# A change to a kernel

A Trainium2 kernel in raw Bass. Each change is traced through the code before it is run; then its result is given, and at the end why.

## The inputs

From the reference program:

~~~python
D_MODEL = 1024
BATCH = 1
SEQ = 256
DEPTH = 1
MIX_WIDTH = D_MODEL
HYENA_WIDTH = MIX_WIDTH // 2
HYENA_ORDER = 2
HYENA_GROUPS = 8
SHORT_CONV_WIDTH = 3
FILTER_EMB_DIM = 33
FILTER_BANDS = (FILTER_EMB_DIM - 1) // 2
FILTER_HIDDEN = 64
DECAY_TARGET = 1e-2
FAST_DECAY_PCT = 0.3
SLOW_DECAY_PCT = 1.5
ATTN_WIDTH = MIX_WIDTH - HYENA_WIDTH
ATTN_HEADS = 4
ATTN_HEAD_DIM = ATTN_WIDTH // (2 * ATTN_HEADS)
Q_BLOCK = 128
HYENA_COLS = (HYENA_ORDER + 1) * HYENA_WIDTH
IN_COLS = HYENA_COLS + 3 * ATTN_WIDTH
N_EXPERTS = 16
EC_CAPACITY_FACTOR = 2
EXPERT_FF = 2816
NORM_EPS = 1e-6
DEPTH_2 = 2
D_FF = 2816
PLE_DIM = 256
CONV_WIDTH = 3
CONV_CH = 512
S5_CH = 512
S5_GROUP = 16
S5_GROUPS = S5_CH // S5_GROUP
S5_STATE = 64
AB_IN = 3 * CONV_CH + S5_CH
N_HEADS = 8
HEAD_DIM = 128
N_KV_HEADS = 2
IDX_HEADS = 8
IDX_DIM = 64
TOPK_MAX = 256
C_SIZES = (N_HEADS * HEAD_DIM, N_KV_HEADS * HEAD_DIM, N_KV_HEADS * HEAD_DIM,
           IDX_HEADS * IDX_DIM, IDX_DIM, IDX_HEADS)
def setup_inputs(seed=0):
    out = dict(first_inputs(seed))
    for name, value in second_inputs(seed + 1).items():
        if name != "x":
            out[name + "_2"] = value
    return out
def setup_inputs(seed=0):
    import zlib
    import numpy as np
    out = dict(_drawn_inputs(seed))
    spreads = {}
    factors = {'filt_freq': 2.883,
     'hyena_norm_g': 3.883,
     'lambda_k1': 3.225,
     'lambda_k2': 2.883,
     'subln_g': 4.519,
     'ffn_norm_g': 4.702,
     'final_norm_g': 8.278,
     's5_lam_re_2': 64.0,
     's5_lam_im_2': 64.0,
     's5_log_dt_2': 64.0,
     's5_b_re_2': 64.0,
     's5_b_im_2': 64.0,
     's5_c_re_2': 64.0,
     's5_c_im_2': 64.0,
     's5_b_glu_2': 64.0,
     's5_w_glu_2': 2.764}
    for name, (base, spread) in spreads.items():
        noise = np.random.default_rng([zlib.crc32(name.encode()), seed]).standard_normal(out[name].shape)
        drawn = base * np.exp(spread * noise) if base else spread * noise
        out[name] = jnp.asarray(drawn.astype(out[name].dtype))
    for name, factor in factors.items():
        out[name] = (out[name] * factor).astype(out[name].dtype)
    return out
~~~

## The kernel

This version passes the check below. Parts that the changes do not touch are left out, as marked.

~~~python
import math
from contextlib import ExitStack
import numpy as np
import concourse.bass as bass
from concourse import mybir
F32 = mybir.dt.float32
F32R = mybir.dt.float32r
I32 = mybir.dt.int32
ALU = mybir.AluOpType
ACT = mybir.ActivationFunctionType
AX = mybir.AxisListType.X
P = 128
S = 256
ST = S // P
D = 1024
DK = D // P
EPS = 1e-6
# ... lines 18 to 23 left out
HEADS, DH = 4, 64
LAM_INIT = 0.8 - 0.6 * math.exp(0.0)
NE, CAP, FF = 16, 32, 2816
NG = 4
FG = FF // NG
# ... lines 29 to 35 left out
DOWN_UNITS = len(DOWN_TILES) * NG // DOWN_LOADS
# ... lines 37 to 42 left out
QH, HD, KVH, IH, ID = 8, 128, 2, 8, 64
TOPK = 64
C_IN = QH * HD + 2 * KVH * HD + IH * ID + ID + IH
SLOT = 3072
SLOTS = 8
WIDE_SLOT = 2 * FF
EXPERT_LOADS = DK + DOWN_LOADS
WIDE = 6
READY = 12
FIRST_WIDE = DK + 3
WIDE_USES = EXPERT_LOADS * NE
# ... lines 54 to 59 stand in the diff
NARROW = 5
S5_SLOTS = 6
S2 = S // 2
ARENA = 16256
NARROW_USES = FF // P + S5_SLOTS + 3
WORK = 12288
FIX = {}
_at = 0
for _n, _w in [("ident", P), ("ones", P), ("group_mean", P), ("mask_b", 2), ("seed1", P), ("seed2", P), ("slot_no", CAP),
# ... lines 69 to 76 left out
for _n, _w in [("ident", P), ("attn_g", DK), ("conv_w", 36), ("conv_b", 12), ("filt", 3), ("zT", S), ("w1", HID), ("w2", HID)]:
# ... lines 78 to 102 left out
class Ring:
    def __init__(self):
        self.marks = [0] * READY
        self.last = [-1] * READY
# ... lines 107 to 118 left out
    def landing(self, n, dmas=1):
# ... lines 120 to 123 left out
        self.last[s] = n
# ... lines 125 to 146 left out
def setup(nc, stack):
    k = Core()
    k.nc = nc
    base = -(-nc.sbuf_base // 32) * 32
# ... lines 151 to 153 left out
    k.early = place("early", EARLY_AT, [P, WIDE_SLOT], F32)
# ... lines 155 to 172 left out
    k.ps = stack.enter_context(nc.psum_tensor("ps", [P, 8, 512], F32))
# ... lines 174 to 178 left out
    k.h_splits = k.w_splits = k.w_highs = 0
    made = {}
    def sem(name):
        if name not in made:
            made[name] = stack.enter_context(nc.semaphore(name))
        return made[name]
    k.sem = sem
    k.vector_order, k.pool_order = InOrder(sem("vector_order")), InOrder(sem("pool_order"))
    k.slot_ready = [k.sem(f"slot_ready{i}") for i in range(READY)]
    k.ready = lambda n: k.slot_ready[Ring.slot_of(n)]
# ... lines 189 to 193 left out
    k.ident = fix(k, "ident")
# ... lines 195 to 204 left out
def wide_slot(k, n, first_one=False):
    if first_one and n in EARLY_LOADS:
        return k.early[:, 0:WIDE_SLOT]
    if first_one and n == ONCE_LOAD:
        return k.arena[:, HT0:HT0 + WIDE_SLOT]
    where, at = WIDE_AT[place_of(n if first_one else n + EXPERT_LOADS)]
    return {"ring": k.ring, "work": k.work}[where][:, at:at + WIDE_SLOT]
def area(core, at, width, /, **shape):
    return view(core.arena[:, R0 + at:R0 + at + width], **shape)
# ... lines 214 to 220 left out
def load_slots(k, sync, weights):
    for n, pairs in weights:
        if k.use.freed[n]:
            sync.wait_ge(k.slot_freed, k.use.freed[n])
        for dst, src in pairs:
            sync.dma_start(dst, src).then_inc(k.ready(n), 16)
# ... lines 227 to 233 left out
    step(vector.scalar_tensor_tensor(out=out, in0=n, scalar=-c1, in1=angle, op0=ALU.mult, op1=ALU.add))
    step(vector.scalar_tensor_tensor(out=out, in0=n, scalar=-c2, in1=out, op0=ALU.mult, op1=ALU.add))
    step(vector.scalar_tensor_tensor(out=out, in0=n, scalar=-c3, in1=out, op0=ALU.mult, op1=ALU.add))
# ... lines 237 to 251 left out
def prologue_buffers(k):
# ... lines 253 to 270 left out
    b.ident, b.attn_g, b.conv_w, b.conv_b, b.filt = (table(n) for n in ("ident", "attn_g", "conv_w", "conv_b", "filt"))
# ... lines 272 to 280 left out
    b.Y = work(k, 6144, 2048, m=FM)
# ... lines 282 to 285 left out
    three, four, five = (lambda at, w, n=n: k.ring[:, n * SLOT + at:n * SLOT + at + w] for n in (3, 4, 5))
# ... lines 287 to 294 left out
    b.sq = view(five(2048, 1024), n=2)
# ... lines 296 to 310 left out
def prologue(k, t, first_out):
    sem = k.sem
# ... lines 313 to 318 left out
    square_sum, root, normed, x_square = sem("ms_ready"), sem("ms_root"), sem("normed"), sem("x_square")
# ... lines 320 to 333 left out
    sq_put, ms_done, at_root, at_inverse = sem("sq_put"), sem("ms_done"), sem("at_root"), sem("at_inverse")
    k.h_splits, k.w_splits, k.w_highs = DK, W_IN_TILES, W_IN_TILES
# ... lines 336 to 349 left out
    scale = DH ** -0.5
# ... lines 351 to 360 left out
    def load(sync):
# ... lines 362 to 366 left out
        for n in range(1, DK - 2):
            sync.dma_start(slot(k, n), t["w_in_tiles"][n]).then_inc(k.ready(n), 16)
# ... lines 369 to 377 left out
        sync.dma_start(slot(k, DK - 1), t["w_in_tiles"][DK - 1]).then_inc(k.ready(DK - 1), 16)
        sync.wait_ge(convolved, 12)
        sync.dma_start(slot(k, DK - 2), t["w_in_tiles"][DK - 2]).then_inc(k.ready(DK - 2), 16)
    def tensor(pe):
# ... lines 382 to 477 left out
        def turn(h):
# ... lines 479 to 509 left out
        for bank in range(4):
# ... lines 511 to 563 left out
        for n in range(2):
            pe.wait_ge(sq_put, n + 1)
# ... lines 566 to 583 left out
        for n in range(first_out, first_out + 3):
            pe.wait_ge(k.ready(n), k.use.mark[n])
# ... lines 586 to 595 left out
    def scalar(act):
        def high(c):
            if c < 3:
                act.wait_ge(w_first_loaded[c], 16)
            elif c % 3 == 0:
                act.wait_ge(k.ready(c // 3), 16)
            act.activation(k.w_high[:, c % HIGHS], raw(c), ACT.Copy).then_inc(win_high, 1)
        def put(c):
# ... lines 604 to 607 left out
            else:
                act.activation(b.qk[:, c - 12, :], k.ps[:, c % 3, 0:S], ACT.Copy).then_inc(copied, 1)
        def put_values(i):
            act.wait_ge(column_done, COLUMNS + 1 + i)
            act.activation(b.v[:, i, :], k.ps[:, 6 + i, :], ACT.Copy).then_inc(copied, 1)
# ... lines 613 to 617 left out
        def sine(layer):
# ... lines 619 to 622 left out
            for ti in range(ST):
                arg = b.arg[ti * HID:(ti + 1) * HID, :]
                first = 1 if ti == 0 else 0
                for part in range(2):
                    act.activation(b.hid_pairs[0:HID, part, ti, :], arg, ACT.Sin)
                    last = act.activation(b.hid_pairs[HID:2 * HID, part, ti, first:], arg[:, first:], ACT.Sin,
                                          scale=1.0 if part == 0 else -1.0)
            last.then_inc(sin_done, 1)
        def put_z(o):
            for ti in range(ST):
                act.wait_ge(z_turned, ST * o + ti + 1)
                act.activation(b.zs[:, ti, :], k.ps[:, ti, :], ACT.Copy).then_inc(z_put, 1)
        def skipped(o, c):
            act.wait_ge(gated, HC * (o - 1) + c + 1) if o else act.wait_ge(convolved, 8 + c + 1)
            act.activation(b.zsk[:, c, :], z[:, c, :], ACT.Copy,
                           scale=fix(k, "skip")[:, 4 * o + c:4 * o + c + 1]).then_inc(skip_put, 1)
        def frequency(i):
            order, mm = i // (FM + 1), i % (FM + 1)
            if mm in (1, 3):
                act.wait_ge(freq_ready, i + 1)
                act.activation(b.K[:, order, mm, :], filter_bank(i), ACT.Copy).then_inc(freq_put, 1)
            if mm == FM:
                act.wait_ge(mixed_dve, 2 * order + 1)
                act.activation(b.Kn[:, order, :], b.K[:, order, 0, :], ACT.Copy).then_inc(freq_put, 1)
                act.wait_ge(freq_put, FREQ_PUTS * order + 3)
                act.activation(b.Kn[0:1, order, :], b.K[0:1, order, 1, :], ACT.Copy).then_inc(freq_put, 1)
# ... lines 649 to 652 left out
                act.activation(b.K[0:1, order, 3, :], filter_bank(i)[32:33, :], ACT.Copy).then_inc(freq_put, 1)
        def exponentials(h):
            act.wait_ge(score_put, h + 1)
            for n in range(4):
                act.activation(b.s[:, h % 2, n, :], b.s[:, h % 2, n, :], ACT.Exp, scale=-1.0,
                               bias=m[:, 8 + 4 * (h % 2) + n:9 + 4 * (h % 2) + n],
                               accum_out=m[:, 16 + 4 * (h % 2) + n:17 + 4 * (h % 2) + n]).then_inc(exp_done, 1)
        def turned(h):
            act.wait_ge(a_turned, h + 1)
            act.activation(b.aT[:, h % 2], k.ps[:, 6, :].rearrange("p (t s) -> p t s", t=ST), ACT.Copy).then_inc(aT_put, 1)
        def output(h):
            act.wait_ge(o_done, h + 1)
            act.activation(b.oT[:, h, :], k.ps[:, 7, 0:S], ACT.Copy).then_inc(o_put, 1)
        def square(c):
            act.wait_ge(gated, HC + c + 1)
            act.activation(b.tmp[:, c, :], z[:, c, :], ACT.Square).then_inc(hy_square, 1)
# ... lines 669 to 671 left out
        act.activation(b.xn[:, 0, :], k.x[:, 0, :], ACT.Square, accum_out=stat[:, 0:1]).then_inc(x_square, 1)
        act.wait_ge(square_sum, 1)
        act.activation(stat[:, 2:4], stat[:, 2:4], ACT.Sqrt).then_inc(root, 1)
        high(0)
        for i, kk in enumerate(KK_ORDER):
# ... lines 677 to 679 left out
            act.activation(k.hT_high[:, kk, :], x_bank(kk), ACT.Copy, scale=b.attn_g[:, kk:kk + 1]).then_inc(hT_high, 1)
# ... lines 681 to 719 left out
        for n in range(2):
            act.wait_ge(o_put, HEADS)
            act.activation(b.sq[:, n, :], b.oT[:, 2 * n:2 * n + 2, :], ACT.Square).then_inc(sq_put, 1)
# ... lines 723 to 725 left out
        act.activation(at_rms, k.ps[:, 6, 0:8], ACT.Sqrt, scale=1.0 / P, bias=eps).then_inc(at_root, 1)
# ... lines 727 to 729 left out
        act.activation(b.hy_m, k.ps[:, 5, 0:4 * HC], ACT.Sqrt, bias=eps).then_inc(at_root, 1)
    def vector(dve):
        step = k.vector_order.on(dve)
# ... lines 733 to 779 left out
        def real_part(o):
            dve.wait_ge(product_put, 8 * o + 8)
            dve.tensor_tensor(b.Y[:, 1, :], b.prods[1][:, 0, :], b.prods[1][:, 1, :], ALU.subtract).then_inc(mixed_dve, 1)
# ... lines 783 to 822 left out
        dve.tensor_scalar(stat[:, 2:4], stat[:, 0:2], 1.0 / D, EPS, ALU.mult, ALU.add).then_inc(square_sum, 1)
        layer_arg(0)
        dve.wait_ge(root, 1)
# ... lines 826 to 829 left out
        for i, kk in enumerate(KK_ORDER):
# ... lines 831 to 899 left out
    def gpsimd(pool):
        step = k.pool_order.on(pool)
# ... lines 902 to 905 left out
        for h in range(HEADS):
            pool.tensor_scalar(b.bias[:, h], b.dist, -slopes[h] / scale, None, ALU.mult).then_inc(bias_put, 1)
        for o in range(NORD):
# ... lines 909 to 912 left out
            pool.tensor_tensor(b.Y[:, 0, :], first[:, 0, :], first[:, 1, :], ALU.subtract).then_inc(mixed, 1)
            pool.wait_ge(product_put, 8 * o + 4)
            pool.tensor_tensor(b.Y[:, 2, :], first[:, 2, :], first[:, 3, :], ALU.add).then_inc(mixed, 1)
            pool.wait_ge(product_put, 8 * o + 6)
            pool.tensor_tensor(b.Y[:, 3, :], second[:, 2, :], second[:, 3, :], ALU.add).then_inc(mixed, 1)
    return load, Stage(tensor, scalar, vector, gpsimd)
def mixer_part(k, pe, first, t, chunks, done=None):
    for half in range(2):
        for kk in chunks:
# ... lines 922 to 927 left out
def mixer_out(k, first, mixT, seed=None, put=None):
    out_done = k.sem("out_done")
    def tensor(pe):
        for n in range(first, first + 3):
            pe.wait_ge(k.ready(n), k.use.mark[n])
# ... lines 933 to 943 left out
def routing(k, first_out):
    sem = k.sem
    out_done = sem("out_done")
    ms_ready, rt_root, r_ready, normed = sem("ms_ready"), sem("ms_root"), sem("rt_h_ready"), sem("normed")
# ... lines 948 to 951 left out
    router_loaded, h_high, h_split = sem("router_loaded"), sem("ffn_h_high"), sem("ffn_h_split")
    h_before = k.h_splits
    k.h_splits = h_before + ST
# ... lines 955 to 1007 left out
    def tensor(pe):
# ... lines 1009 to 1011 left out
        for t in range(ST):
            pe.wait_ge(normed, 2 + t + 1)
            for half in range(2):
                for j in range(4):
                    kk = 4 * half + j
                    last = pe.transpose(k.ps[:, 4 + 2 * t + half, j * P:(j + 1) * P], k.x[:, t, kk * P:(kk + 1) * P], k.ident)
# ... lines 1018 to 1026 left out
        for t in range(ST):
            last = pe.transpose(k.ps[:, 1, t * NE:(t + 1) * NE], logitT[0:NE, t * P:(t + 1) * P], k.ident[0:NE, 0:NE])
        last.then_inc(aff_turned, 1)
        keep_busy(k, pe, 7, 5)
        pe.wait_ge(aff_ready, 3)
        for t in range(ST):
            last = pe.transpose(k.ps[0:NE, 2, t * P:(t + 1) * P], aff[:, t, :], k.ident)
        last.then_inc(aff_turned, 1)
        keep_busy(k, pe, 7, 12)
        pe.wait_ge(slots_ready, 1)
        for t in range(ST):
            last = pe.transpose(k.ps[:, 3, t * NE:(t + 1) * NE], count[0:NE, t * P:(t + 1) * P], k.ident[0:NE, 0:NE])
        last.then_inc(slots_turned, 1)
        keep_busy(k, pe, 7, 1)
    def scalar(act):
        def put_turned(t):
            for half in range(2):
                act.wait_ge(hT_bank, 4 + 2 * t + half + 1)
                act.activation(k.hT[:, 4 * half:4 * half + 4, t * P:(t + 1) * P],
                               k.ps[:, 4 + 2 * t + half, :].rearrange("p (k s) -> p k s", k=4), ACT.Copy).then_inc(xT_put, 1)
        def scaled(t):
            act.activation(h[:, t, :], k.x[:, t, :], ACT.Copy, scale=m[:, 4 + t:5 + t]).then_inc(r_ready, 1)
            act.activation(h_parts[0][:, t, :], k.x[:, t, :], ACT.Copy, scale=m[:, 4 + t:5 + t]).then_inc(h_high, 1)
        put_turned(0)
        act.wait_ge(ms_ready, 2)
        act.activation(m[:, 2:4], m[:, 2:4], ACT.Sqrt).then_inc(rt_root, 1)
# ... lines 1053 to 1056 left out
        for t in range(ST):
            act.activation(aff[:, t, :], logit[:, t, :], ACT.Exp, bias=m[:, 6 + t:7 + t],
                           accum_out=m[:, 8 + t:9 + t]).then_inc(aff_exp, 1)
        scaled(1)
        for kk in range(DK):
            act.wait_ge(xin_done, kk + 1)
            act.activation(k.xfirst[:, kk, :], k.ps[:, 4 + kk % 4, 0:CAP], ACT.Copy,
                           scale=fix(k, "ffn_g")[:, kk:kk + 1]).then_inc(xin_put, 1)
    def put_gathered(act):
        for kk in range(DK):
            act.wait_ge(xin_done, DK + kk + 1)
            act.activation(k.xin[:, kk, :], k.ps[:, 4 + kk % 4, :], ACT.Copy,
                           scale=fix(k, "ffn_g")[:, kk:kk + 1]).then_inc(xin_put, 1)
    k.put_gathered = put_gathered
    def vector(dve):
        step = k.vector_order.on(dve)
# ... lines 1073 to 1087 left out
        dve.tensor_scalar(m[:, 2:4], m[:, 0:2], 1.0 / D, EPS, ALU.mult, ALU.add).then_inc(ms_ready, 1)
        dve.wait_ge(rt_root, 2)
        dve.reciprocal(m[:, 4:6], m[:, 2:4]).then_inc(r_ready, 1)
# ... lines 1091 to 1099 left out
        step(dve.reciprocal(m[:, 8:10], m[:, 8:10]))
# ... lines 1101 to 1103 left out
        for r in range(CAP // 8):
# ... lines 1105 to 1112 left out
        dve.tensor_tensor(pick[:, :, 0:CAP], slot_of[:, :, 0:1].to_broadcast([P, ST, CAP]),
                          fix(k, "slot_no").unsqueeze(1).to_broadcast([P, ST, CAP]), ALU.is_equal).then_inc(pick_ready, 1)
        for t in range(ST):
            dve.tensor_tensor(pick[:, t, CAP:].rearrange("p (e c) -> p e c", e=NE - 1),
                              slot_of[:, t, 1:].unsqueeze(2).to_broadcast([P, NE - 1, CAP]),
                              fix(k, "slot_no").unsqueeze(1).to_broadcast([P, NE - 1, CAP]),
                              ALU.is_equal).then_inc(pick_ready, 1)
        dve.wait_ge(pick_ready, 1 + ST)
        for t in range(ST):
            dve.tensor_tensor(pickw[:, t, :].rearrange("p (e c) -> p e c", e=NE),
                              pick[:, t, :].bitcast(F32).rearrange("p (e c) -> p e c", e=NE),
                              aff[:, t, :].unsqueeze(2).to_broadcast([P, NE, CAP]), ALU.mult).then_inc(weight_ready, 1)
# ... lines 1125 to 1130 left out
def experts(k, base, expert_w, final_norm_g, rates):
    nc = k.nc
    sem = k.sem
    x_ready, gate_up_done, silu_put, hidden_put = sem("ex_x_ready"), sem("gate_up_done"), sem("silu_put"), sem("hidden_put")
    turned, hidT_put, hidT_rest_put, down_done, y_put = sem("ex_turned"), sem("hidT_put"), sem("hidT_rest_put"), sem("down_done"), sem("y_put")
    xe = area(k, 7680, 256, k=DK)
    silu = area(k, 2048, FG)
    hidden = area(k, 2048 + FG, FG)
    hidT = area(k, 7936, (FT + 1) * P, m=FT + 1)
    k.final_g = area(k, 10880, DK)
# ... lines 1141 to 1146 stand in the diff
    for e in range(2, NE):
        for n in range(per):
            k.use.landing(base + per * e + n)
    for n in range(per - WIDE, per):
        where, at = WIDE_AT[place_of(EXPERT_LOADS + n)]
        if where == "ring":
            k.use.hold([c for c in range(SLOTS) if c * SLOT < at + WIDE_SLOT and at < (c + 1) * SLOT], base + per * (NE - 1) + n)
    k.use.hold([EARLY_READY], base + EARLY_LOADS[1])
# ... lines 1155 to 1161 stand in the diff
                    if n == 0:
                        sync.wait_ge(k.slot_freed, DK)
                    elif where == "work":
                        sync.wait_ge(mix_put, 2 + HC)
                    elif at >= 2 * WIDE_SLOT:
                        sync.wait_ge(mix_put, 2)
                    elif at == WIDE_SLOT:
                        sync.wait_ge(k.slot_freed, DK + 1)
                    else:
                        sync.wait_ge(k.slot_freed, DK + 3)
                elif first_one and n == ONCE_LOAD:
                    sync.wait_ge(sem("logits_done"), 1)
                elif first_one:
                    sync.wait_ge(k.slot_freed, base + n - WIDE - 1)
                elif second_one and n < 3:
                    sync.wait_ge(k.slot_freed, per + (base + n - WIDE - 1))
# ... lines 1178 to 1189 stand in the diff
        with pool.Fori(1, NE) as e:
            pool.wait_ge(gate_up_done, e + 1)
            pool.tensor_copy(xe, k.xin[:, :, bass.ds(e * CAP, CAP)]).then_inc(x_ready, 1)
    def tensor(pe):
        pe.sem_inc(gate_up_done, 1)
        def expert(e, last_one=False, first_one=False):
            if first_one:
# ... lines 1197 to 1200 left out
            if last_one:
                pe.wait_ge(y_put, NE)
                for n, bank in enumerate(EARLY_BANKS):
                    weighted_sum(k, pe, range(NG - 1), n // 2, n % 2, bank).then_inc(sem("sum_done"), 1)
            for kk in range(DK):
                if first_one:
# ... lines 1207 to 1209 left out
                pe.wait_ge(k.ready(base + kk) if first_one else k.ready(base + per + kk), landed(e, kk))
                weights = wide_slot(k, kk, first_one)
                for w in range(2):
                    for half in range(2):
                        for g in range(NG):
                            at = w * FF + g * FG + half * FH
                            last = pe.matmul(k.ps[32 * g:32 * g + CAP, 2 * w + half, 0:FH],
                                             k.xfirst[:, kk, :] if first_one else xe[:, kk, :], weights[:, at:at + FH],
# ... lines 1218 to 1221 left out
            if first_one:
# ... lines 1223 to 1226 left out
            for m in range(FT + 1):
                w = P if m < FT else FR
                last = pe.transpose(k.ps[0:w, 4 + m // 4, (m % 4) * P:(m % 4 + 1) * P], hidden[:, m * P:m * P + w], k.ident)
                if m == 0:
                    last.then_inc(k.slot_freed, 1)
            last = pe.transpose(k.ps[:, 5, 2 * P:3 * P], hidden[:, FG - P:FG], k.ident)
            last.then_inc(turned, 1)
            pe.wait_ge(hidT_put, e + 1)
            pe.wait_ge(hidT_rest_put, e + 1)
            pe.wait_ge(y_put, e + 1)
# ... lines 1237 to 1244 stand in the diff
                                     wide_slot(k, n, first_one)[:, unit * 256:(unit + 1) * 256],
                                     start=(i == 0), stop=(i == len(DOWN_TILES) - 1))
                if n < per - 1:
                    last.then_inc(k.slot_freed, 1)
            last.then_inc(down_done, 1)
            pe.drain().then_inc(k.slot_freed, 1)
        expert(0, first_one=True)
        with pe.Fori(1, NE - 1) as e:
            expert(e)
        expert(NE - 1, last_one=True)
    def scalar(act):
# ... lines 1256 to 1258 left out
        def gate(e):
            act.wait_ge(gate_up_done, e + 2)
            for half in range(2):
                act.activation(silu[:, half * FH:(half + 1) * FH], k.ps[:, half, 0:FH], ACT.Silu).then_inc(silu_put, 1)
        def put_hidden(e):
            act.wait_ge(turned, e + 1)
            act.activation(hidT[:, 0:4, :], k.ps[:, 4, :], ACT.Copy).then_inc(hidT_put, 1)
        gate(0)
        k.put_gathered(act)
        put_hidden(0)
        with act.Fori(1, NE) as e:
            gate(e)
            put_hidden(e)
# ... lines 1272 to 1278 stand in the diff
                                         k.ps[:, 2 + half, 0:FH], ALU.mult)
            last.then_inc(hidden_put, 1)
            between(dve)
            dve.wait_ge(turned, four * NG + (i + 1))
            dve.tensor_copy(hidT[:, 4, :], k.ps[:, 5, 0:P])
# ... lines 1284 to 1289 stand in the diff
            last.then_inc(y_put, 1)
        for i in range(NG):
            expert(0, i, *([k.put_weights] if i == 0 else []))
        with dve.Fori(1, NE // NG - 1) as four:
            for i in range(NG):
                expert(four, i)
        for i in range(NG - 1):
            expert(NE // NG - 1, i)
        step = k.vector_order.on(dve)
        for n, bank in enumerate(EARLY_BANKS):
# ... lines 1300 to 1306 stand in the diff
    for _ in range(count):
        pe.matmul(k.ps[:, bank, 0:256], k.ident, k.arena[:, 0:256], start=True, stop=True)
def weighted_sum(k, pe, parts, t, half, bank):
    for q in parts:
        last = pe.matmul(k.ps[:, bank, :], k.weightT[:, q, t * P:(t + 1) * P], k.Y[:, q, half * 512:(half + 1) * 512],
                         start=(q == parts[0]), stop=(q == parts[-1]))
    return last
class Turn:
    def __init__(self, k):
        self.k, self.x_put, self.bank = k, k.sem("x_put"), k.sem("x_turned")
        self.act_put, self.dve_put = k.sem("hT_act"), k.sem("hT_dve")
        k.hT_act, k.hT_dve = 4, 4
        k.source = self
    def wait(self, engine, t, kk):
        engine.wait_ge((self.dve_put, self.act_put)[kk // 2 % 2], 2 * (kk // 4) + kk % 2 + 1)
    def wait_tile(self, engine, t):
        engine.wait_ge(self.act_put, 4)
# ... lines 1324 to 1335 stand in the diff
        for b in banks:
            engine.wait_ge(self.bank, b + 1)
            for i in range(2):
                kk = 2 * b + i
                write(k.hT[:, kk, :], k.ps[:, 4 + b, i * S:(i + 1) * S], k.final_g[:, kk:kk + 1])
    def scalar(self, act):
        self.copy(act, lambda out, src, g: act.activation(out, src, ACT.Copy, scale=g).then_inc(self.act_put, 1), (1, 3))
    def vector(self, dve):
        self.copy(dve, lambda out, src, g: dve.tensor_scalar(out, src, g, None, ALU.mult).then_inc(self.dve_put, 1), (0, 2))
def experts_combine(k):
    sem = k.sem
# ... lines 1347 to 1371 stand in the diff
        for t in range(ST):
            for half in range(2):
# ... lines 1374 to 1387 stand in the diff
        k.begin[0].gpsimd(pool)
    return Stage(tensor, scalar, vector, gpsimd)
class Splits:
    def __init__(self, high, low, by_tile=False):
        self.high, self.low, self.by_tile = high, low, by_tile
class NormAndTurn:
    def __init__(self, k, sums_done, sums_before, factor, bank=4, ahead=0, seed=None, gap=None, middle=None, behind=None):
        sem = k.sem
        self.bank, self.ahead = bank, ahead
        self.spare = (7, 0) if bank == 4 else (7, 7)
        self.k, self.sums_done, self.sums_before, self.factor = k, sums_done, sums_before, factor
# ... lines 1399 to 1405 left out
        self.var_ready, self.root, self.ab_ready = sem("ln_var_ready"), sem("ln_root"), sem("ln_ab_ready")
# ... lines 1407 to 1420 left out
    def tensor(self, pe):
        k = self.k
        keep_busy(k, pe, self.spare[0], self.ahead)
        if self.gap:
            self.gap(pe)
        for t in range(ST):
            if t:
                if self.middle:
                    self.middle(pe)
                else:
                    keep_busy(k, pe, self.spare[0], 3)
            for half in range(2):
                pe.wait_ge(self.normed[t], 2 * self.u + half + 1)
                for j in range(4):
                    kk = 4 * half + j
                    last = pe.transpose(k.ps[:, self.bank + 2 * t + half, j * P:(j + 1) * P], k.x[:, t, kk * P:(kk + 1) * P], k.ident)
# ... lines 1437 to 1442 left out
    def copy(self, engine, write, t, half, put):
        k = self.k
        engine.wait_ge(self.turned, 2 * ST * self.u + 2 * t + half + 1)
        for j in range(4):
            kk = 4 * half + j
            g, b = (fix(k, n)[:, DK * self.u + kk:DK * self.u + kk + 1] for n in ("ln_g", "ln_b"))
            write(k.hT[:, kk, t * P:(t + 1) * P], k.ps[:, self.bank + 2 * t + half, j * P:(j + 1) * P], g, b).then_inc(put, 1)
    def scalar(self, act):
        k = self.k
        for t in range(ST):
            act.wait_ge(self.var_ready, ST * self.u + t + 1)
            act.activation(self.of(t, 14), self.of(t, 14), ACT.Sqrt).then_inc(self.root, 1)
            if t == 0:
                act.wait_ge(self.ab_ready, self.u + 1)
                for half in range(2):
                    act.activation(k.x[:, 0, half * 512:(half + 1) * 512], k.ps[:, half, :], ACT.Identity,
                                   scale=self.of(0, 15), bias=self.of(0, 16)).then_inc(self.normed[0], 1)
        write = lambda out, src, g, b: act.activation(out, src, ACT.Identity, scale=g, bias=b)
# ... lines 1461 to 1480 left out
    def vector(self, dve):
        k = self.k
        step = k.vector_order.on(dve)
# ... lines 1484 to 1489 left out
        def scale(t):
            dve.wait_ge(self.root, ST * self.u + t + 1)
            step(dve.reciprocal(self.of(t, 15), self.of(t, 14)))
# ... lines 1493 to 1497 left out
        scale(0).then_inc(self.ab_ready, 1)
        statistics(1, 1)
        variance(1)
        step(scale(1))
        for half in range(2):
# ... lines 1503 to 1510 left out
        for kk in range(DK):
# ... lines 1512 to 1514 left out
        for kk in range(DK):
# ... lines 1516 to 1518 left out
def ffn_weights(k, base, w):
    loads = []
    for c in range(FC):
        k.use.landing(base + c)
        loads.append((base + c, [(slot(k, base + c), w[c])]))
    return loads
def ffn(k, u, base, slots=SLOTS, beside=None, project=None):
    sem = k.sem
    (h_high, h_split, w13_high, w2_high, w13_split, w2_split, pair_done, silu_put, hidden_put,
     hidden_high, hidden_split, sums_done) = (
        sem(f"ffn_{s}") for s in ("h_high", "h_split", "w13_high", "w2_high", "w13_split", "w2_split", "pair_done", "silu_put", "hidden_put", "hidden_high", "hidden_split",
# ... lines 1530 to 1543 left out
    bank = lambda c, w: 4 + 2 * (c % 2) + w
    assert R0 + 3072 <= ARENA - PARTS
    before = FC * u
    h_before, w_before, high_before = k.h_splits, k.w_splits, k.w_highs
    k.h_splits, k.w_splits, k.w_highs = h_before + DK, w_before + 2 * FC, high_before + 2 * FC
    UNROLL = slots if slots % 2 == 0 else 2 * slots
    TURNS = FC // UNROLL
    def landed(c, e):
        return e * (16 * UNROLL // slots) + k.use.mark[base + c]
# ... lines 1553 to 1594 left out
        pair(0, first_one=True)
# ... lines 1596 to 1607 left out
    def pair_high(act, c, w, e=0):
        if w == 0:
            act.wait_ge(k.ready(base + c), landed(c, e))
        act.activation(k.w13[:, c % 2, w, 0], raw(c, w), ACT.Copy).then_inc(w13_high, 1)
# ... lines 1612 to 1622 left out
    def high(act, kk, cols):
        act.activation(k.hsplit[:, kk, 0, cols], k.hT[:, kk, cols], ACT.Copy).then_inc(h_high, 1)
# ... lines 1625 to 1631 left out
        for kk in range(4):
            low(dve, kk, slice(0, S))
    k.begin["first lows", u] = first_half
    def scalar(act):
        def down_high(c, e=0):
            if c:
                act.wait_ge(k.slot_freed, e * UNROLL + (base + c - 1))
            act.activation(k.w2[:, c % 2, 0], slot(k, base + c)[:, 2 * D:3 * D], ACT.Copy).then_inc(w2_high, 1)
        def chunk(c, e=0):
            for w in range(2):
                act.wait_ge(pair_done, e * (2 * UNROLL) + (2 * (before + c) + w + 1))
                act.activation(sums[:, w, :], k.ps[:, bank(c, w), S:2 * S], ACT.Copy).then_inc(rest_put, 1)
            act.wait_ge(sum_put, e * (2 * UNROLL) + (2 * (before + c) + 1))
            act.activation(silu[:, c % 2, :], sums[:, 0, :], ACT.Silu).then_inc(silu_put, 1)
# ... lines 1646 to 1650 left out
            act.activation(k.hidsplit[:, c % 2, 0], hidden[:, c % 2, :], ACT.Copy).then_inc(hidden_high, 1)
# ... lines 1652 to 1676 left out
    def vector(dve):
# ... lines 1678 to 1681 left out
        def chunk(c, e=0):
            for w in range(2):
                dve.wait_ge(rest_put, e * (2 * UNROLL) + (2 * (before + c) + w + 1))
                dve.tensor_tensor(sums[:, w, :], sums[:, w, :], k.ps[:, bank(c, w), 0:S], ALU.add).then_inc(sum_put, 1)
            dve.wait_ge(silu_put, e * UNROLL + (before + c + 1))
# ... lines 1687 to 1743 left out
        step, sm = self.k.vector_order.on(dve), self.sm
# ... lines 1745 to 1751 left out
        step(dve.scalar_tensor_tensor(out=sm(5), in0=sm(4), scalar=-1.0, in1=sm(4), op0=ALU.mult, op1=ALU.max))
# ... lines 1753 to 1775 left out
    return area(k, 3072, 2048, n=4), s5_upper(k, 6144, 2048, n=4)
# ... lines 1777 to 1785 left out
        step, sm = k.pool_order.on(pool), s5_small(k)
# ... lines 1787 to 1846 left out
def conv_s5(k, base):
    sem = k.sem
# ... lines 1849 to 1875 left out
    k.h_splits, k.w_splits, k.w_highs = h_before + DK, w_before + len(DVE_LOWS), high_before + len(ROUNDED)
    conv_w = fix(k, "conv_w2")
    out_done = sem("out_done")
    def h_high_of(act, kk, cols):
        if kk == 0:
            act.wait_ge(q["bc_put"], 1)
        act.activation(hT_high[:, kk, cols], k.hT[:, kk, cols], ACT.Copy).then_inc(h_high, 1)
# ... lines 1883 to 1902 left out
    def put_high(act, i):
        act.wait_ge(k.ready(base + i // 3), k.use.mark[base + i // 3])
        act.activation(column_high(i), raw(i), ACT.Copy).then_inc(w_high, 1)
# ... lines 1906 to 1937 left out
    def tensor(pe):
        def column(i, rows=range(DK)):
            if i in PLAIN:
                pe.wait_ge(k.ready(base + i // 3), k.use.mark[base + i // 3])
# ... lines 1942 to 2027 left out
        for n in range(n_out, n_out + 3):
            pe.wait_ge(k.ready(n), k.use.mark[n])
        pe.wait_ge(q["ya_put"], 2)
        for kk in range(2):
# ... lines 2032 to 2043 left out
        for kk in range(2, 4):
# ... lines 2045 to 2055 left out
    def scalar(act):
        def copied(i):
            act.wait_ge(q["column_done"], B["column_done"] + i + 1)
            if i < 4:
                out, bank = by_parity(u[:, i, :]), column_bank(i).rearrange("p (t two) -> p two t", two=2)
            else:
                out, bank = gates[:, (i - 4) // 3, (i - 4) % 3, :], column_bank(i)
            act.activation(out, bank, ACT.Copy).then_inc(q["copied"], 1)
        for n in range(4):
            act.wait_ge(q["bc_turned"], n + 1)
            act.activation(bT[:, n], k.ps[:, n, :].rearrange("p (q c) -> p q c", q=4), ACT.Copy).then_inc(q["bc_put"], 1)
# ... lines 2067 to 2087 left out
        step = k.vector_order.on(dve)
# ... lines 2089 to 2166 left out
def projection(k, base):
# ... lines 2168 to 2170 left out
    def project(pe, t):
        if t == 0:
            pe.wait_ge(k.ready(n_proj), k.use.mark[n_proj])
        for half in range(2):
# ... lines 2175 to 2180 left out
def ple(k, u, base, project, out=None):
    sem = k.sem
    proj_done, gate_done, sig_put, part_put, turned, x_put, stored = (
        sem(f"ple_{s}") for s in ("proj_done", "gate_done", "sig_put", "part_put", "turned", "x_put", "stored"))
    before = 2 * ST * u
    h_high, h_split, w_high, w_split = (sem(f"ffn_{s}") for s in ("h_high", "h_split", "w13_high", "w13_split"))
    h_before, w_before, high_before = k.h_splits, k.w_splits, k.w_highs
    k.h_splits, k.w_splits, k.w_highs = h_before + ST * DK, w_before + DK, high_before + DK
# ... lines 2189 to 2193 left out
    def h_high_of(act, kk, cols):
        act.activation(k.hsplit[:, kk, 0, cols], k.hT[:, kk, cols], ACT.Copy).then_inc(h_high, 1)
# ... lines 2196 to 2200 left out
    def put_high(act, kk):
        if kk % 3 == 0:
            act.wait_ge(k.ready(base + kk // 3), k.use.mark[base + kk // 3])
        act.activation(w_parts(kk)[0], raw(kk), ACT.Copy).then_inc(w_high, 1)
# ... lines 2205 to 2209 left out
        for kk in (2, 3):
# ... lines 2211 to 2213 left out
    class Put:
        def wait(self, engine, t, kk):
            engine.wait_ge(x_put, before + 2 * t + kk // 4 + 1)
        def wait_tile(self, engine, t):
            engine.wait_ge(x_put, before + 2 * t + 2)
    k.source = put = Put()
    def tensor(pe):
# ... lines 2221 to 2232 left out
        def turn(i):
# ... lines 2234 to 2256 left out
        for kk in range(4, DK):
# ... lines 2258 to 2271 left out
    def store(act, i):
        t, cols = i // 2, slice((i % 2) * 512, (i % 2 + 1) * 512)
        act.wait_ge(x_put, before + i + 1)
        act.dma_start(out[0, t * P:(t + 1) * P, cols], k.x[:, t, cols]).then_inc(stored, 16)
    def vector(dve):
        dve.wait_ge(w_split, w_before + 4)
        for kk in range(4, DK):
# ... lines 2279 to 2283 left out
        def add(i):
            t, half = i // 2, i % 2
            dve.wait_ge(turned, before + i + 1)
            if out is None:
                x = k.hT[:, 4 * half:4 * half + 4, t * P:(t + 1) * P]
                dve.tensor_tensor(x, x, k.ps[:, i, :].rearrange("p (k s) -> p k s", k=4), ALU.add).then_inc(x_put, 1)
            else:
                dve.wait_ge(part_put, before + i + 1)
                dve.tensor_tensor(k.x[:, t, half * 512:(half + 1) * 512], sig[:, i, :], k.ps[:, i, :],
                                  ALU.add).then_inc(x_put, 1)
# ... lines 2294 to 2308 left out
def sparse_attention(k, base, causal, positions):
    sem = k.sem
# ... lines 2311 to 2350 left out
    scale = HD ** -0.5
# ... lines 2352 to 2356 left out
    k.h_splits, k.w_splits, k.w_highs = h_before + ST * DK, w_before + 2 * C_SLOTS - len(POOL_LOWS), high_before + 2 * (C_SLOTS - 1)
# ... lines 2358 to 2382 left out
    def h_high_of(act, kk, cols):
        act.activation(k.c_hT_high[:, kk, cols], k.hT[:, kk, cols], ACT.Copy).then_inc(h_high, 1)
# ... lines 2385 to 2393 left out
    def tensor(pe):
        def columns(n, between=lambda kk: None):
# ... lines 2396 to 2451 left out
        def turn(h):
# ... lines 2453 to 2509 left out
    def scalar(act):
        def high(n):
            act.wait_ge(k.ready(base + n), k.use.mark[base + n])
            for half in range(2):
                act.activation(w_part(n, 0)[:, rows(half)], by_chunk(slot(k, base + n), n)[:, rows(half)],
                               ACT.Copy).then_inc(w_high, 1)
# ... lines 2516 to 2568 left out
        def exponentials(h):
            act.wait_ge(q["score_put"], B["score_put"] + h + 1)
            for t in range(ST):
                act.activation(s[:, h % 4, t, seen(t)], s[:, h % 4, t, seen(t)], ACT.Exp, scale=-1.0, bias=neg(h)[:, t:t + 1],
                               accum_out=total(h)[:, t:t + 1]).then_inc(q["exp_done"], 1)
        def output(h):
            act.wait_ge(q["o_done"], B["o_done"] + h + 1)
            act.activation(mixT[:, h, :], k.ps[:, 4 + h % 2, 0:S], ACT.Copy).then_inc(q["o_put"], 1)
# ... lines 2577 to 2583 left out
    def vector(dve):
        step = k.vector_order.on(dve)
# ... lines 2586 to 2594 left out
        step(dve.scalar_tensor_tensor(out=arg[:, 1], in0=arg[:, 0], scalar=-1.0, in1=arg[:, 0], op0=ALU.mult, op1=ALU.max))
# ... lines 2596 to 2637 left out
        def inverse(h):
            dve.wait_ge(q["exp_done"], B["exp_done"] + 2 * h + 2)
            dve.reciprocal(total(h), total(h)).then_inc(q["vector_put"], 1)
# ... lines 2641 to 2654 left out
        step = k.pool_order.on(pool)
# ... lines 2656 to 2658 left out
        for half in range(2):
# ... lines 2660 to 2673 left out
    def first_columns(pool):
        step = k.pool_order.on(pool)
        pool.wait_ge(k.ready(base), k.use.mark[base])
        for half in range(2):
# ... lines 2678 to 2894 left out
~~~

## The check

Each version is built for the chip and then run in the instruction-level simulator with its race detector on. The run must end, and the outputs must be finite and agree with the reference within bounds. A version can fail by a data race, a semaphore race, a deadlock, NaN or inf, wrong values, a read of memory that it has not written, or a refusal by the build. The simulator fills memory that was never written with NaN and refuses most reads of bytes that still belong to an earlier tile. The race detector takes semaphore waits and drains, with what follows from them, as order. Queue order serves between TensorE's matmuls and transposes, except in the row-tile case below; on another engine it does not order a compute instruction's write after an earlier compute instruction's read, whatever the distance. It also counts as data races, when nothing orders them, two engines on one PSUM bank and 32-partition quadrant, reads included; two matmuls from different row tiles of one tiling mode into one bank and quadrant; and two Pool instructions in which different Q7 cores both read or both write the same 16 partitions, the cores being counted from each operand's start partition. A wait on an engine's compute instruction covers its earlier compute instructions. Most reads of SBUF or PSUM bytes last written under another tensor's name are refused, padding included.

## Change 1, to the kernel above

~~~diff
--- before.py
+++ after.py
@@ -54,6 +54,7 @@
 WIDE_AT = [("ring", 3 * WIDE_SLOT), ("ring", 2 * WIDE_SLOT), ("work", 0), ("work", WIDE_SLOT), ("ring", WIDE_SLOT), ("ring", 0)]
 EARLY_AT, EARLY_READY, EARLY_LOADS = 4 * WIDE_SLOT, 5, (0, WIDE + 2)
 ONCE_READY, ONCE_LOAD = 4, WIDE + 1
+FINAL_UNITS = 16
 RING = EARLY_AT + WIDE_SLOT
 DMA_SCRATCH = 1024
 FIRST_NARROW = FIRST_WIDE + WIDE_USES
@@ -1141,6 +1142,9 @@
     k.Y = area(k, 3584, NG * D, q=NG)
     mix_put = sem("mix_put")
     per = EXPERT_LOADS
+    final_part = sem("ffn_h_split")
+    k.h_splits += 16
+    final_mark = k.h_splits
     first_mark = [k.use.landing(base + n) for n in range(per)]
     mark = [k.use.landing(base + per + n) for n in range(per)]
     again = 16 * per // WIDE
@@ -1155,7 +1159,7 @@
     def landed(e, n):
         return first_mark[n] if isinstance(e, int) and e == 0 else (e - 1) * again + mark[n]
     def load(sync):
-        def expert(e, first_one=False, second_one=False):
+        def expert(e, first_one=False, second_one=False, last_one=False):
             for n in range(per):
                 if first_one and n <= WIDE:
                     where, at = WIDE_AT[place_of(n)]
@@ -1178,12 +1182,17 @@
                 else:
                     sync.wait_ge(k.slot_freed, e * per + (base + n - WIDE + 1))
                 ready = k.ready(base + n) if first_one else k.ready(base + per + n)
+                if last_one and n == per - 1:
+                    for a, z, landing in ((0, FINAL_UNITS * 256, final_part), (FINAL_UNITS * 256, WIDE_SLOT, ready)):
+                        sync.dma_start(wide_slot(k, n)[:, a:z], expert_w[e, n, :, a:z]).then_inc(landing, 16)
+                    continue
                 sync.dma_start(wide_slot(k, n, first_one),
                                expert_w[bass.ds(e, 1), n].rearrange("e p f -> p (e f)")).then_inc(ready, 16)
         expert(0, first_one=True)
         expert(1, second_one=True)
-        with sync.Fori(2, NE) as e:
+        with sync.Fori(2, NE - 1) as e:
             expert(e)
+        expert(NE - 1, last_one=True)
     def gpsimd(pool):
         pool.wait_ge(sem("weight_ready"), 2)
         pool.wait_ge(sem("xin_put"), 2 * DK)
@@ -1237,8 +1246,13 @@
             for n in range(DK, per):
                 if last_one:
                     keep_busy(k, pe, 3, 4)
-                pe.wait_ge(k.ready(base + n) if first_one else k.ready(base + per + n), landed(e, n))
+                if last_one and n == per - 1:
+                    pe.wait_ge(final_part, final_mark)
+                else:
+                    pe.wait_ge(k.ready(base + n) if first_one else k.ready(base + per + n), landed(e, n))
                 for unit in range(DOWN_UNITS):
+                    if last_one and n == per - 1 and unit == FINAL_UNITS:
+                        pe.wait_ge(k.ready(base + per + n), landed(e, n))
                     i, j = divmod((n - DK) * DOWN_UNITS + unit, NG)
                     g, m = DOWN_TILES[i]
                     last = pe.matmul(k.ps[32 * j:32 * j + CAP, 6, 0:256], hidT[:, m, 32 * g:32 * g + CAP],
@@ -1272,7 +1286,7 @@
     def vector(dve):
         dve.sem_inc(y_put, 1)
         rates.vector(dve)
-        def expert(four, i, between=lambda dve: None):
+        def expert(four, i, between=lambda dve: None, last_one=False):
             for half in range(2):
                 dve.wait_ge(silu_put, four * (2 * NG) + (2 * i + half + 1))
                 last = dve.tensor_tensor(hidden[:, half * FH:(half + 1) * FH], silu[:, half * FH:(half + 1) * FH],
@@ -1284,6 +1298,11 @@
             dve.tensor_copy(hidT[0:FR, 5, :], k.ps[0:FR, 5, P:2 * P])
             dve.tensor_copy(hidT[FR:P, 5, 0:P - CAP], k.ps[FR:P, 5, 2 * P + CAP:3 * P]).then_inc(hidT_rest_put, 1)
             dve.wait_ge(down_done, four * NG + (i + 1))
+            if last_one:
+                for g in (0, 2):
+                    dve.tensor_copy(k.Y[CAP * i:CAP * (i + 1), four, g * 256:(g + 1) * 256],
+                                    k.ps[32 * g:32 * g + CAP, 6, 0:256]).then_inc(y_put, 1)
+                return
             for g in range(NG):
                 last = dve.tensor_copy(k.Y[CAP * i:CAP * (i + 1), bass.ds(four, 1), g * 256:(g + 1) * 256]
                                        .rearrange("p q d -> p (q d)"), k.ps[32 * g:32 * g + CAP, 6, 0:256])
@@ -1300,7 +1319,7 @@
             dve.wait_ge(sem("sum_done"), n + 1)
             part = k.x[:, n // 2, (n % 2) * 512:(n % 2 + 1) * 512]
             step(dve.tensor_tensor(part, part, k.ps[:, bank, :], ALU.add))
-        expert(NE // NG - 1, NG - 1)
+        expert(NE // NG - 1, NG - 1, last_one=True)
     return load, Stage(tensor, scalar, vector, gpsimd)
 EARLY_BANKS = (7, 4, 5, 6)
 def keep_busy(k, pe, bank, count):
@@ -1324,12 +1343,15 @@
         engine.wait_ge(self.dve_put, 4)
     def tensor(self, pe):
         k = self.k
-        pe.wait_ge(self.x_put, 2 * ST)
-        for b in range(4):
-            for j in range(4):
-                kk, t = 2 * b + j // 2, j % 2
-                last = pe.transpose(k.ps[:, 4 + b, j * P:(j + 1) * P], k.x[:, t, kk * P:(kk + 1) * P], k.ident)
-            last.then_inc(self.bank, 1)
+        for t in range(ST):
+            if t:
+                keep_busy(k, pe, 3, 2)
+            for kk in range(DK):
+                pe.wait_ge(self.x_put, 2 + kk // 4 + 1 if t else 2)
+                last = pe.transpose(k.ps[:, 4 + kk // 2, (kk % 2) * S + t * P:(kk % 2) * S + (t + 1) * P],
+                                    k.x[:, t, kk * P:(kk + 1) * P], k.ident)
+                if t and kk % 2:
+                    last.then_inc(self.bank, 1)
     def copy(self, engine, write, banks):
         k = self.k
         engine.wait_ge(k.sem("g_loaded"), 16)
@@ -1347,25 +1369,31 @@
     sum_done, x_summed, squared = sem("sum_done"), sem("hy_square"), sem("sq_put")
     summed_before, squared_before = HC, 2
     ms_ready, root, y_put = sem("ms_ready"), sem("ms_root"), sem("y_put")
-    sq, act_sq = area(k, 1024, 1024), area(k, 0, 1024)
+    act_sq = area(k, 0, 2048, t=ST)
     m = misc(k, 10, 30)
     turn = Turn(k)
+    act_y = sem("silu_put")
     def tensor(pe):
-        pe.wait_ge(y_put, NE + 1)
         for t in range(ST):
             for half in range(2):
+                pe.wait_ge(y_put, NE + half + 1)
+                pe.wait_ge(act_y, 2 * NE + half + 1)
                 weighted_sum(k, pe, [NG - 1], t, half, 2 * t + half).then_inc(sum_done, 1)
-        keep_busy(k, pe, 7, 7)
+        keep_busy(k, pe, 7, 5)
         turn.tensor(pe)
     def scalar(act):
         act.wait_ge(sem("down_done"), NE)
+        for g in (1, 3):
+            act.activation(k.Y[P - CAP:P, NG - 1, g * 256:(g + 1) * 256], k.ps[32 * g:32 * g + CAP, 6, 0:256],
+                           ACT.Copy).then_inc(act_y, 1)
         k.begin[0].scalar(act)
-        act.wait_ge(x_summed, summed_before + 2)
-        act.activation(act_sq, k.x[:, 0, :], ACT.Square, accum_out=m[:, 0:1]).then_inc(squared, 1)
-        act.wait_ge(ms_ready, 3)
-        act.activation(m[:, 2:4], m[:, 2:4], ACT.Sqrt).then_inc(root, 1)
+        for t in range(ST):
+            act.wait_ge(x_summed, summed_before + 2 * t + 2)
+            act.activation(act_sq[:, t, :], k.x[:, t, :], ACT.Square, accum_out=m[:, t:t + 1]).then_inc(squared, 1)
+            act.wait_ge(ms_ready, 3 + t)
+            act.activation(m[:, 2 + t:3 + t], m[:, 2 + t:3 + t], ACT.Sqrt).then_inc(root, 1)
         act.wait_ge(x_summed, summed_before + 2 * ST + 1)
-        act.activation(k.x[:, 0, :], k.x[:, 0, :], ACT.Copy, scale=m[:, 4:5]).then_inc(turn.x_put, 2)
+        act.activation(k.x[:, 1, 512:], k.x[:, 1, 512:], ACT.Copy, scale=m[:, 5:6]).then_inc(turn.x_put, 1)
         turn.scalar(act)
     def vector(dve):
         step = k.vector_order.on(dve)
@@ -1374,14 +1402,17 @@
                 dve.wait_ge(sum_done, 4 + 2 * t + half + 1)
                 part = k.x[:, t, half * 512:(half + 1) * 512]
                 dve.tensor_tensor(part, part, k.ps[:, 2 * t + half, :], ALU.add).then_inc(x_summed, 1)
-        dve.wait_ge(x_summed, summed_before + 2 * ST)
-        step(dve.tensor_tensor_reduce(sq, k.x[:, 1, :], k.x[:, 1, :], 1.0, 0.0, ALU.mult, ALU.add, m[:, 1:2]))
-        dve.wait_ge(squared, squared_before + 1)
-        dve.tensor_scalar(m[:, 2:4], m[:, 0:2], 1.0 / D, EPS, ALU.mult, ALU.add).then_inc(ms_ready, 1)
-        dve.wait_ge(root, 3)
-        dve.reciprocal(m[:, 4:6], m[:, 2:4]).then_inc(x_summed, 1)
-        dve.wait_ge(x_summed, summed_before + 2 * ST + 1)
-        dve.tensor_scalar(k.x[:, 1, :], k.x[:, 1, :], m[:, 5:6], None, ALU.mult).then_inc(turn.x_put, 2)
+        for t in range(ST):
+            dve.wait_ge(squared, squared_before + t + 1)
+            dve.tensor_scalar(m[:, 2 + t:3 + t], m[:, t:t + 1], 1.0 / D, EPS, ALU.mult, ALU.add).then_inc(ms_ready, 1)
+            dve.wait_ge(root, 3 + t)
+            if t == 0:
+                step(dve.reciprocal(m[:, 4:5], m[:, 2:3]))
+                dve.tensor_scalar(k.x[:, 0, :], k.x[:, 0, :], m[:, 4:5], None, ALU.mult).then_inc(turn.x_put, 2)
+            else:
+                dve.reciprocal(m[:, 5:6], m[:, 3:4]).then_inc(x_summed, 1)
+                dve.wait_ge(x_summed, summed_before + 2 * ST + 1)
+                dve.tensor_scalar(k.x[:, 1, 0:512], k.x[:, 1, 0:512], m[:, 5:6], None, ALU.mult).then_inc(turn.x_put, 1)
         turn.vector(dve)
     def gpsimd(pool):
         pool.wait_ge(turn.x_put, 2 * ST)
~~~

### Trace

**Step 1. Inventory.**
- Constants: `FINAL_UNITS = 16`.
- `experts` setup: `final_part = sem("ffn_h_split")`, `k.h_splits += 16`, `final_mark`.
- `load`: expert 15 leaves the `Fori`. Its last load (n = 11) becomes two DMAs, one on `final_part` and one on `ready`.
- PE `expert`: the wait for n = 11 is split in two, the second at unit 16.
- DVE `expert`: `last_one` copies only g = 0 and 2 of bank 6 into `k.Y`, with two `y_put` increments.
- `Turn.tensor`: transposes go by tile t into banks 4 to 7, waiting on `x_put` at 2, 3 and 4, with `keep_busy` in bank 3.
- `experts_combine` tensor: waits on `y_put` and `act_y` (`silu_put`).
- Scalar: copies g = 1 and 3, does both Squares, takes roots per tile, and scales the right half of `k.x[:, 1]`.
- Vector: statistics per tile; it scales tile 0 and the left half of tile 1.

**Step 2. Split load sizes.** `WIDE_SLOT = 5632` is 22 units of 256. Piece one is columns 0:4096 (units 0 to 15) and piece two is 4096:5632 (units 16 to 21). Both sides have shape [128, z-a]. `wide_slot(k, n)[:, a:z]` and `expert_w[e, n, :, a:z]` use integer e = 15. The PE waits on `final_part` before unit 0 and on `ready` before unit 16, so each byte is waited for. The `ready` total is unchanged, at 16 for that load. `Fori(2, NE - 1)` makes trips 2 to 14 and the Python call handles 15, so no expert is lost.

**Step 3. Can `final_mark` be met by other increments?** The prologue sets `k.h_splits` to 8, routing adds 2, and the mark becomes 10 + 16 = 26. The DMA is issued only after `slot_freed` has reached expert 15's count, after routing's use. Later splits of h need the new `hT`, which needs this expert's sums. Only the full 16 gives 26. The Trainium skill's DMA page advises a dedicated semaphore that is 0 at its first DMA use. This one is at 10, yet the arithmetic holds if those ten increments are complete.

**Step 4. Does `k.h_splits` serve anything else?** Later stages take `h_before = k.h_splits`. Both `h_high` and `h_split` grow by one per chunk there, and no `k.h_highs` exists: setup has only `k.h_splits = k.w_splits = k.w_highs = 0`. If the waits on `ffn_h_high` also use `h_before`, they now ask for 16 increments that nobody makes, and the next stage would hang. Those wait lines are left out, so this stays a serious possibility and is not proven.

**Step 5. Bank 6 read by two engines.** The DVE reads partitions 0:32 and 64:96; ACT reads `32 * g` for g = 1 and 3, partitions 32:64 and 96:128. The PSUM page allows different quadrants of one bank at once. Both follow `down_done` at 16. They write `k.Y[96:128, 3, ...]` in disjoint columns: 0:256 and 512:768 by DVE, 256:512 and 768:1024 by ACT. This split is clean.

**Step 6. `y_put` and `act_y` counts.** `y_put` starts at 1 and is 16 after expert 14, then 17 after g = 0 and 18 after g = 2. `silu_put` is 32 after 16 experts, then 33 after g = 1 and 34 after g = 3. For half 0 the PE waits for 17 and 33, which covers g = 0 and 1; for half 1 it waits for 18 and 34, covering g = 2 and 3. Each of these counters is incremented by a single engine at this point, so the thresholds name particular writes.

**Step 7. Statistics.** For t = 0 ACT waits for `x_summed` at HC + 2, squares, and increments `squared` to 3. The DVE then writes m[2:3] and raises `ms_ready` to 3; ACT takes the root, `root` 3. For t = 1 the values are HC + 4, 4, 4 and 4. `act_sq` covers area columns 0:2048 and `silu` starts at 2048, so they do not overlap. The reciprocal into m[4:5] is passed through `step` before its use as scalar. The reciprocal into m[5:6] raises `x_summed` to HC + 5, which both ACT and DVE await. The DVE's scaling of tile 0 follows ACT's Square through `root`.

**Step 8. `keep_busy(k, pe, 3, 2)` at t = 1.** It writes bank 3, which the DVE read in the last sum. The PE has already passed `x_put` at 2. That DVE increment comes after all four additions, and a wait on an engine's compute instruction covers its earlier compute instructions. The bank 3 suspicion is answered by `pe.wait_ge(self.x_put, ... 2)` in the t = 0 pass.

**Step 9. `x_put` at t = 1.** The increments are:
- DVE on tile 0: `.then_inc(turn.x_put, 2)`, giving 2.
- DVE on `k.x[:, 1, 0:512]`: `.then_inc(turn.x_put, 1)`.
- ACT on `k.x[:, 1, 512:]`: `.then_inc(turn.x_put, 1)`.

Both tile 1 writers are released by the same `x_summed` value HC + 5, and neither waits for the other. The PE's wait is `2 + kk // 4 + 1 if t else 2`. For kk = 0 to 3 it is 3, and the transpose reads columns 0:512, the DVE's half. For kk = 4 to 7 it is 4. If ACT finishes first, `x_put` is 3 while the DVE is still scaling columns 0:512. The transpose at kk = 0 would then read bytes being written. So the value 3 can be met by either engine's increment. Does another edge order the DVE before ACT's increment? ACT's preceding wait is on the reciprocal, which comes before the DVE's scaling, so nothing does. The wait at 4 needs both and is sound. The old code waited only for `2 * ST`, the full sum, and had no such gap.

**Step 10. Remaining consumers.** `pool.wait_ge(turn.x_put, 2 * ST)` waits for 4, the full total. `self.bank` is raised once per odd kk at t = 1, values 1 to 4, after both tiles of that bank are written. The copies wait for b + 1, so the PE has finished each bank.

**Step 11. Weighing.** The wait for 3 in `Turn.tensor` is ambiguous on every schedule in terms of order, even where timing makes the DVE finish first. It comes in the combine, ahead of any hang from the inflated `k.h_splits`, which rests on unprinted lines. The same gap also permits a data race on `k.x[:, 1, 0:512]`, but its root is one semaphore threshold that two engines' increments can meet. The forecast is a semaphore race, with a deadlock in the following stage as the main alternative.

Verdict before the run: it fails with a semaphore race (chance of passing: 4 in 100).

### Result

The version failed with a semaphore race.

~~~text
SemaphoreRace: PE (I-2377) waits for semaphore $202 x_put >= 3, which can be met by DVE (I-9947) (incremented it to 3) and also by Activation (I-7440) (incremented it to 4): on hardware the wait may pass after either.
~~~

## Trying a fix

Step 9 found it: PE's `x_put >= 3` accepts DVE's left-half or ACT's right-half increment; the message shows 3 and 4. `act_y` must carry ACT's half, with Pool waiting on both. Step 4's likely hang is mended too: `ffn_w13_split` has its own total, `k.w_splits`.

~~~diff
--- before.py
+++ after.py
@@ -1143,7 +1143,7 @@
     mix_put = sem("mix_put")
     per = EXPERT_LOADS
-    final_part = sem("ffn_h_split")
-    k.h_splits += 16
-    final_mark = k.h_splits
+    final_part = sem("ffn_w13_split")
+    k.w_splits += 16
+    final_mark = k.w_splits
     first_mark = [k.use.landing(base + n) for n in range(per)]
     mark = [k.use.landing(base + per + n) for n in range(per)]
@@ -1348,5 +1348,8 @@
                 keep_busy(k, pe, 3, 2)
             for kk in range(DK):
-                pe.wait_ge(self.x_put, 2 + kk // 4 + 1 if t else 2)
+                if t and kk >= 4:
+                    pe.wait_ge(k.sem("silu_put"), 2 * NE + 3)
+                else:
+                    pe.wait_ge(self.x_put, 2 * t + 2)
                 last = pe.transpose(k.ps[:, 4 + kk // 2, (kk % 2) * S + t * P:(kk % 2) * S + (t + 1) * P],
                                     k.x[:, t, kk * P:(kk + 1) * P], k.ident)
@@ -1394,5 +1397,5 @@
             act.activation(m[:, 2 + t:3 + t], m[:, 2 + t:3 + t], ACT.Sqrt).then_inc(root, 1)
         act.wait_ge(x_summed, summed_before + 2 * ST + 1)
-        act.activation(k.x[:, 1, 512:], k.x[:, 1, 512:], ACT.Copy, scale=m[:, 5:6]).then_inc(turn.x_put, 1)
+        act.activation(k.x[:, 1, 512:], k.x[:, 1, 512:], ACT.Copy, scale=m[:, 5:6]).then_inc(act_y, 1)
         turn.scalar(act)
     def vector(dve):
@@ -1413,8 +1416,9 @@
                 dve.reciprocal(m[:, 5:6], m[:, 3:4]).then_inc(x_summed, 1)
                 dve.wait_ge(x_summed, summed_before + 2 * ST + 1)
-                dve.tensor_scalar(k.x[:, 1, 0:512], k.x[:, 1, 0:512], m[:, 5:6], None, ALU.mult).then_inc(turn.x_put, 1)
+                dve.tensor_scalar(k.x[:, 1, 0:512], k.x[:, 1, 0:512], m[:, 5:6], None, ALU.mult).then_inc(turn.x_put, 2)
         turn.vector(dve)
     def gpsimd(pool):
         pool.wait_ge(turn.x_put, 2 * ST)
+        pool.wait_ge(act_y, 2 * NE + 3)
         k.begin[0].gpsimd(pool)
     return Stage(tensor, scalar, vector, gpsimd)
~~~

`x_put` now rises only on DVE, to 2 and then 4; `act_y` rises only on ACT, from 34 to 35. Each threshold therefore names one write, and the halves may still be scaled side by side. The main risk is the split load's new semaphore: its starting total is taken to equal `k.w_splits`, and its later waits likely use `w_before`, both resting mostly on left-out lines. Passing looks more likely than not. Chance of passing: 66 in 100.

The patched version passed the check.

The run confirms the patched program as a whole; it was not run on a chip. The patch cures the fault: each counter names one engine's half, and the parallel scaling and the split load stay. No part of the change is given up. The move to `ffn_w13_split` guessed at left-out lines, as the try said with "likely"; no run tested that hunk alone, so neither the hang nor its mending is proven.

## Why change 1 failed

For a wait for at least a count, an increment that the wait did not count is safe when ordered after that wait, or after the increments it counted. ACT's increment was ordered after neither. Before the change, the PE waited for the full total, `2 * ST`, which needed both writers.

A chip could be harmed too. The Trainium skill's architecture page has engines running independently, synchronised only through semaphores, so with ACT first the PE could transpose columns 0:512 before the DVE has scaled them (not run).

The trace in hindsight. Step 9 decided it, and the message confirms the pair of engines and the value. Recounted: the mark 8 + 2 + 16 = 26, 4096 / 256 = 16 units, `y_put` 17 and 18, `silu_put` 33 and 34, `squared` 3 and 4.

Step 4, the inflated `k.h_splits`, rested on left-out wait lines, and the runs leave it open. The patched version no longer adds to that total: the 16 go to `k.w_splits`, beside which the code keeps a separate `k.w_highs`. The load number 11 in step 1 also rests on a left-out `DOWN_LOADS`.

To carry over. When two engines increment the same semaphore, check each wait below the full total: if an increment that the wait does not count is ordered neither after the wait nor after the increments it counts, and can meet the wait in place of one of them, either engine can meet the wait, and it does not name the write being read.
